# Prompt attention: first-block scores as paired high/low key products, with the split key, value and probability buffers laid out again and the sample-query copies and a wait moved

A Trainium2 kernel in raw Bass, reviewed for correctness before it was run.

## The reference

~~~python
import functools
import jax, jax.numpy as jnp
from jax import lax
import numpy as np
D_MODEL = 1024
BATCH = 1
SEQ = 256
DEPTH = 2
DEC_BATCH = 8
DEC_SEQ = 1
PAST_LEN = 1024
PAGE_SIZE = 128
N_A_LAYERS = DEPTH // 2
N_B_LAYERS = DEPTH - N_A_LAYERS
CHUNK = 128
D_SGU = 2 * D_MODEL
SGU_GROUPS = 8
SGU_GROUP_DIM = D_SGU // SGU_GROUPS
N_HEADS = 16
QK_NOPE_DIM = 128
QK_ROPE_DIM = 64
V_HEAD_DIM = 128
Q_LORA_RANK = 384
KV_LORA_RANK = 256
ROPE_THETA = 10000.0
D_FF = -(-8 * D_MODEL // (3 * 256)) * 256
ATTN_SCALE = (QK_NOPE_DIM + QK_ROPE_DIM) ** -0.5
EPS = 1e-6
Q_BLOCK = 128
kernel_name = "yoco_chunk_sgu_mla_decoder_step"
def rmsnorm(x, g):
    xf = x.astype(jnp.float32)
    y = xf * lax.rsqrt(jnp.mean(xf * xf, axis=-1, keepdims=True) + EPS)
    return (y * g.astype(jnp.float32)).astype(x.dtype)
def rope(x, pos):
    inv = ROPE_THETA ** (-jnp.arange(0, QK_ROPE_DIM, 2, dtype=jnp.float32) / QK_ROPE_DIM)
    ang = pos[:, None] * inv[None, :]
    ang = ang.reshape((ang.shape[0],) + (1,) * (x.ndim - 3) + (ang.shape[1],))
    cos, sin = jnp.cos(ang), jnp.sin(ang)
    x1, x2 = jnp.split(x.astype(jnp.float32), 2, axis=-1)
    return jnp.concatenate([x1 * cos - x2 * sin, x2 * cos + x1 * sin], axis=-1).astype(x.dtype)
def swiglu(h, w_in, w_out):
    g, u = jnp.split(h @ w_in, 2, axis=-1)
    return (jax.nn.silu(g) * u) @ w_out
def chunk_sgu(h, w_in, v_norm, w_s, b_s, w_out):
    z = jax.nn.gelu(h @ w_in)
    u, v = jnp.split(z, 2, axis=-1)
    v = rmsnorm(v, v_norm)
    B, L, _ = v.shape
    Lp = -(-L // CHUNK) * CHUNK
    vp = jnp.pad(v, ((0, 0), (0, Lp - L), (0, 0)))
    vc = vp.reshape(B, Lp // CHUNK, CHUNK, SGU_GROUPS, SGU_GROUP_DIM)
    ws = w_s * jnp.tril(jnp.ones((CHUNK, CHUNK), dtype=w_s.dtype))
    mixed = jnp.einsum('gts,bcsgd->bctgd', ws, vc) + jnp.transpose(b_s)[:, :, None]
    mixed = mixed.reshape(B, Lp, D_SGU)[:, :L]
    return (u * mixed) @ w_out, v
def shared_kv(h, norm_g, w_dkv, lat_norm, pos):
    ckr = rmsnorm(h, norm_g) @ w_dkv
    c = rmsnorm(ckr[..., :KV_LORA_RANK], lat_norm)
    kr = rope(ckr[..., KV_LORA_RANK:], pos)
    return c, kr
def mla_query(hn, w_dq, q_norm, w_uq, w_uk, pos):
    B, L, _ = hn.shape
    cq = rmsnorm(hn @ w_dq, q_norm)
    q = (cq @ w_uq).reshape(B, L, N_HEADS, QK_NOPE_DIM + QK_ROPE_DIM)
    q_nope, q_rope = q[..., :QK_NOPE_DIM], q[..., QK_NOPE_DIM:]
    q_rope = rope(q_rope, pos)
    q_lat = jnp.einsum('blhd,chd->blhc', q_nope, w_uk)
    return q_lat, q_rope
def attend_prompt(q_lat, q_rope, c, kr):
    B, L = q_lat.shape[:2]
    qb = min(Q_BLOCK, L)
    nb = L // qb
    ql = q_lat.reshape(B, nb, qb, N_HEADS, KV_LORA_RANK).transpose(1, 0, 2, 3, 4)
    qr = q_rope.reshape(B, nb, qb, N_HEADS, QK_ROPE_DIM).transpose(1, 0, 2, 3, 4)
    kpos = jnp.arange(L)
    def block(args):
        i, qlb, qrb = args
        s = (jnp.einsum('bqhc,bkc->bhqk', qlb, c, preferred_element_type=jnp.float32)
             + jnp.einsum('bqhr,bkr->bhqk', qrb, kr, preferred_element_type=jnp.float32)) * ATTN_SCALE
        qpos = i * qb + jnp.arange(qb)
        s = jnp.where(kpos[None, :] <= qpos[:, None], s, -jnp.inf)
        p = jax.nn.softmax(s, axis=-1).astype(c.dtype)
        return jnp.einsum('bhqk,bkc->bqhc', p, c)
    o = lax.map(block, (jnp.arange(nb), ql, qr))
    return o.transpose(1, 0, 2, 3, 4).reshape(B, L, N_HEADS, KV_LORA_RANK)
def attend_sample(q_lat, q_rope, c_new, kr_new, c_past, kr_past):
    s_past = (jnp.einsum('bqhc,bkc->bhqk', q_lat, c_past, preferred_element_type=jnp.float32)
              + jnp.einsum('bqhr,bkr->bhqk', q_rope, kr_past, preferred_element_type=jnp.float32))
    s_new = (jnp.einsum('bqhc,bkc->bhqk', q_lat, c_new, preferred_element_type=jnp.float32)
             + jnp.einsum('bqhr,bkr->bhqk', q_rope, kr_new, preferred_element_type=jnp.float32))
    n = c_new.shape[1]
    s_new = jnp.where(jnp.tril(jnp.ones((n, n), dtype=bool)), s_new, -jnp.inf)
    s = jnp.concatenate([s_past, s_new], axis=-1) * ATTN_SCALE
    p = jax.nn.softmax(s, axis=-1).astype(c_new.dtype)
    P = c_past.shape[1]
    return (jnp.einsum('bhqk,bkc->bqhc', p[..., :P], c_past)
            + jnp.einsum('bhqk,bkc->bqhc', p[..., P:], c_new))
def trunk(x, pos, attend, norm_mix, sgu_w_in, sgu_v_norm, sgu_w_s, sgu_b_s, sgu_w_out,
          norm_ffn, ffn_w_in, ffn_w_out, kv_norm, w_dkv, kv_latent_norm, w_uk, w_uv,
          w_dq, q_norm, w_uq, w_o, final_norm):
    h = x
    v_rows = []
    c = kr = None
    for l in range(DEPTH):
        hn = rmsnorm(h, norm_mix[l])
        if l < N_A_LAYERS:
            a_out, v = chunk_sgu(hn, sgu_w_in[l], sgu_v_norm[l], sgu_w_s[l], sgu_b_s[l], sgu_w_out[l])
            h = h + a_out
            v_rows.append(v)
        else:
            j = l - N_A_LAYERS
            q_lat, q_rope = mla_query(hn, w_dq[j], q_norm[j], w_uq[j], w_uk, pos)
            o_lat = attend(q_lat, q_rope, c, kr)
            o = jnp.einsum('blhc,chv->blhv', o_lat, w_uv)
            h = h + o.reshape(o.shape[0], o.shape[1], N_HEADS * V_HEAD_DIM) @ w_o[j]
        h = h + swiglu(rmsnorm(h, norm_ffn[l]), ffn_w_in[l], ffn_w_out[l])
        if l == N_A_LAYERS - 1:
            c, kr = shared_kv(h, kv_norm, w_dkv, kv_latent_norm, pos)
    return rmsnorm(h, final_norm), c, kr, jnp.stack(v_rows)
def setup_inputs(seed: int = 0) -> dict:
    key = jax.random.key(seed)
    ks = jax.random.split(key, 26)
    f32 = jnp.float32
    def w(k, shape, fan_in):
        return jax.random.normal(k, shape, f32) * fan_in ** -0.5
    def gain(k, shape):
        return 1.0 + 0.05 * jax.random.normal(k, shape, f32)
    n_pages = PAST_LEN // PAGE_SIZE
    n_used = DEC_BATCH * n_pages
    n_phys = n_used + max(1, n_used // 4)
    perm = jax.random.permutation(ks[3], n_phys)[:n_used]
    page_table = perm.reshape(DEC_BATCH, n_pages).astype(jnp.int32)
    return {
        "x_prompt": jax.random.normal(ks[0], (BATCH, SEQ, D_MODEL), f32),
        "x_sample": jax.random.normal(ks[1], (DEC_BATCH, DEC_SEQ, D_MODEL), f32),
        "cache_kv_latent": jax.random.normal(ks[2], (n_phys, PAGE_SIZE, KV_LORA_RANK), f32),
        "cache_k_rope": jax.random.normal(ks[4], (n_phys, PAGE_SIZE, QK_ROPE_DIM), f32),
        "page_table": page_table,
        "norm_mix": gain(ks[5], (DEPTH, D_MODEL)),
        "sgu_w_in": w(ks[6], (N_A_LAYERS, D_MODEL, 2 * D_SGU), D_MODEL),
        "sgu_v_norm": gain(ks[7], (N_A_LAYERS, D_SGU)),
        "sgu_w_s": 0.5 * w(ks[8], (N_A_LAYERS, SGU_GROUPS, CHUNK, CHUNK), CHUNK),
        "sgu_b_s": 1.0 + 0.1 * jax.random.normal(ks[9], (N_A_LAYERS, SGU_GROUPS, CHUNK), f32),
        "sgu_w_out": w(ks[10], (N_A_LAYERS, D_SGU, D_MODEL), D_SGU),
        "norm_ffn": gain(ks[11], (DEPTH, D_MODEL)),
        "ffn_w_in": w(ks[12], (DEPTH, D_MODEL, 2 * D_FF), D_MODEL),
        "ffn_w_out": w(ks[13], (DEPTH, D_FF, D_MODEL), D_FF),
        "kv_norm": gain(ks[14], (D_MODEL,)),
        "w_dkv": w(ks[15], (D_MODEL, KV_LORA_RANK + QK_ROPE_DIM), D_MODEL),
        "kv_latent_norm": gain(ks[16], (KV_LORA_RANK,)),
        "w_uk": w(ks[17], (KV_LORA_RANK, N_HEADS, QK_NOPE_DIM), KV_LORA_RANK),
        "w_uv": w(ks[18], (KV_LORA_RANK, N_HEADS, V_HEAD_DIM), KV_LORA_RANK),
        "w_dq": w(ks[19], (N_B_LAYERS, D_MODEL, Q_LORA_RANK), D_MODEL),
        "q_norm": gain(ks[20], (N_B_LAYERS, Q_LORA_RANK)),
        "w_uq": w(ks[21], (N_B_LAYERS, Q_LORA_RANK, N_HEADS * (QK_NOPE_DIM + QK_ROPE_DIM)), Q_LORA_RANK),
        "w_o": w(ks[22], (N_B_LAYERS, N_HEADS * V_HEAD_DIM, D_MODEL), N_HEADS * V_HEAD_DIM),
        "final_norm": gain(ks[23], (D_MODEL,)),
    }
def reference(x_prompt, x_sample, cache_kv_latent, cache_k_rope, page_table,
              norm_mix, sgu_w_in, sgu_v_norm, sgu_w_s, sgu_b_s, sgu_w_out,
              norm_ffn, ffn_w_in, ffn_w_out, kv_norm, w_dkv, kv_latent_norm, w_uk, w_uv,
              w_dq, q_norm, w_uq, w_o, final_norm):
    params = (norm_mix, sgu_w_in, sgu_v_norm, sgu_w_s, sgu_b_s, sgu_w_out,
              norm_ffn, ffn_w_in, ffn_w_out, kv_norm, w_dkv, kv_latent_norm, w_uk, w_uv,
              w_dq, q_norm, w_uq, w_o, final_norm)
    pos_p = jnp.arange(x_prompt.shape[1], dtype=jnp.float32)
    y_prompt, kv_latent_prompt, k_rope_prompt, _ = trunk(x_prompt, pos_p, attend_prompt, *params)
    n_seq, n_pages = page_table.shape
    c_past = cache_kv_latent[page_table].reshape(n_seq, n_pages * PAGE_SIZE, KV_LORA_RANK)
    kr_past = cache_k_rope[page_table].reshape(n_seq, n_pages * PAGE_SIZE, QK_ROPE_DIM)
    pos_s = jnp.arange(x_sample.shape[1], dtype=jnp.float32) + PAST_LEN
    attend_s = functools.partial(attend_sample, c_past=c_past, kr_past=kr_past)
    y_sample, kv_latent_sample, k_rope_sample, sgu_v_sample = trunk(x_sample, pos_s, attend_s, *params)
    return (y_prompt, y_sample, kv_latent_prompt, k_rope_prompt, kv_latent_sample, k_rope_sample, sgu_v_sample)
_drawn_inputs = setup_inputs
def setup_inputs(seed=0):
    import zlib
    import numpy as np
    out = dict(_drawn_inputs(seed))
    spreads = {}
    factors = {'q_norm': 8.0}
    for name, (base, spread) in spreads.items():
        noise = np.random.default_rng([zlib.crc32(name.encode()), seed]).standard_normal(out[name].shape)
        drawn = base * np.exp(spread * noise) if base else spread * noise
        out[name] = __import__('jax').numpy.asarray(drawn.astype(out[name].dtype))
    for name, factor in factors.items():
        out[name] = (out[name] * factor).astype(out[name].dtype)
    return out
~~~

## The kernel before

This version passed the check below.

Parts that the change does not touch are left out, as marked.

~~~python
from contextlib import ExitStack
import numpy as np
import concourse.bass as bass
from concourse import mybir
F32 = mybir.dt.float32
F32R = mybir.dt.float32r
I32 = mybir.dt.int32
ACT = mybir.ActivationFunctionType
ALU = mybir.AluOpType
AX = mybir.AxisListType.X
P = 128
D = 1024
NP_, NS = 256, 8
T = NP_ + NS
KD = D // P
DS = 2048
KS = DS // P
GROUPS = 8
FF = 2816
KF = FF // P
H = 16
PAIRS = H // 2
LAT, ROPE, NOPE = 256, 64, 128
KL = LAT // P
QR = 384
KQ = QR // P
PAGES, PHYS = 8, 80
KEYT = LAT + ROPE
PAGE = KEYT + LAT
BUFS = 3
SCALE = float((NOPE + ROPE) ** -0.5)
EPS = 1e-6
NEG = -3.0e38
PAST = 1024
THETA = 10000.0
BLK = 8
SLAB = BLK * P
RING = 4
AHEAD = 3
BANKS = 4
FO = 3
X2_AT = 24736
STAGES = {}
# ... lines 44 to 50 left out
SLABS = _s
NORMS = [("mix0", D, KD), ("v", DS, KS), ("ffn0", D, KD), ("mix1", D, KD), ("q", QR, KQ), ("lat", LAT, KL),
         ("ffn1", D, KD), ("final", D, KD)]
NQ = {name: q for q, (name, _, _) in enumerate(NORMS)}
ACC0 = [sum(n for _, _, n in NORMS[:q]) for q in range(len(NORMS))]
SQ0 = [sum(n for _, _, n in NORMS[:q]) for q in range(len(NORMS))]
STEPS = 2
WARM = 12
def wait(eng, sem, c, i=0, k=0):
    if isinstance(i, int):
        if c + k * i > 0:
            eng.wait_ge(sem, c + k * i)
    else:
        eng.wait_ge(sem, i * k + c if k else c)
def build(nc, xT, w_stream, w_uv, gains, v_gain, lat_gain, q_gain, wsT, ws00_in, bs, cosT, sinT, w_ukT, pages, table,
          y_out, c_out, kr_out, v_out):
    with ExitStack() as ctx:
        def sb(name, shape, dt=F32, c=ctx):
            return c.enter_context(nc.sbuf_tensor(name, shape, dt))
        def sem(name):
            return ctx.enter_context(nc.semaphore(name))
        ps = ctx.enter_context(nc.psum_tensor("ps", [P, 8, 512], F32))
# ... lines 73 to 92 left out
        G = {"mix0": 0, "mix1": 1, "ffn0": 2, "ffn1": 3, "kv": 4, "final": 5}
# ... lines 94 to 122 left out
            f_end = sb("f_end", [P, 1], c=f)
        with ExitStack() as g:
            x2_gap = sb("x2_gap", [P, X2_AT], c=g)
            x2hi = sb("x2hi", [P, KD, T], F32R, g)
            x2lo = sb("x2lo", [P, KD, T], F32R, g)
        ohi = sb("ohi", [P, H, T], F32R)
        olo = sb("olo", [P, H, T], F32R)
        qrb = sb("qrb", [P, H, NP_], F32R)
        cT = sb("cT", [P, KL, T])
        kr = sb("kr", [P, T])
        cThi = sb("cThi", [P, KL, NP_], F32R)
        cTlo = sb("cTlo", [P, KL, NP_], F32R)
        krhi = sb("krhi", [P, NP_], F32R)
        krlo = sb("krlo", [P, NP_], F32R)
        pg = sb("pg", [P, BUFS, PAGES, PAGE])
        qsl = sb("qsl", [P, KL, NS, H])
        qsr = sb("qsr", [P, 2, NS, H])
        qns = sb("qns", [P, H, NS])
        swap = work[:, 6, 0:P]
        def parts(x):
            x = x.rearrange("p a b -> p (a b)")
            return (x[:, 0:3 * T].rearrange("p (a b) -> p a b", a=3),
                    x[:, 0:2 * NP_].rearrange("p (a b) -> p a b", a=2),
                    x[:, 3 * T:3 * T + 6 * P].rearrange("p (a b) -> p a b", a=2),
                    x[:, 3 * T + 6 * P:3 * T + 6 * P + 2 * NP_].rearrange("p (a b) -> p a b", a=2))
        cqhi, vhi, pthi, khi = parts(xhi[:])
        cqlo, vlo, ptlo, klo = parts(xlo[:])
        acc = ps[:, 5, 0:T]
        Rq = tt[:, 2, :]
        pr = tt[:].rearrange("p a t -> p (a t)")[:, 0:6 * P].rearrange("p (e k) -> p e k", e=2)
        ps_ = sq[:].rearrange("p a t -> p (a t)")[:, 0:2 * P]
        pT = sq[:].rearrange("p a t -> p (a t)")[:, 2 * P:4 * P].rearrange("p (b k) -> p b k", b=2)
        flat = work[:].rearrange("p a t -> p (a t)")
        os_ = flat[:, 0:NS * LAT].rearrange("p (s c) -> p s c", s=NS)
        qlt = flat[:, 0:4 * LAT].rearrange("p (a c) -> p a c", a=4)
        qrs = flat[:, 7 * T:7 * T + PAIRS * NS].rearrange("p (a s) -> p a s", a=PAIRS)
        last_pages = pg[:, BUFS - 1].rearrange("p g k -> p (g k)")
        ukT = last_pages[:, 0:H * LAT].rearrange("p (h c) -> p h c", h=H)
        uvraw = last_pages[:, 0:H * LAT].rearrange("p (h v) -> p h v", v=P)
# ... lines 162 to 198 left out
        swap_done, cqr_done, lat_done, cqs_done, cqhi_done, cqlo_done, krs_done, krsin_done, krswap_done, krsum_done, kr_done, krhi_done, krlo_done = map(
            sem, ("swap_done", "cqr_done", "lat_done", "cqs_done", "cqhi_done", "cqlo_done", "krs_done", "krsin_done", "krswap_done", "krsum_done", "kr_done", "krhi_done",
                  "krlo_done"))
        gqs_done, c_done, ct_done, cthi_done, ctlo_done, zero_done = map(
            sem, ("gqs_done", "c_done", "ct_done", "cthi_done", "ctlo_done", "zero_done"))
        q_done, qnhi_done, qlow_done, rope_cos, rope_sin, rope_swap, qr_done, qrhi_done, qrlo_done = map(
            sem, ("q_done", "qnhi_done", "qlow_done", "rope_cos", "rope_sin", "rope_swap", "qr_done", "qrhi_done", "qrlo_done"))
        qns_done, qrs_done, qsr_done, ql_done, qla_done, qlb_done, qlt_done, qsla_done, qslb_done = map(
            sem, ("qns_done", "qrs_done", "qsr_done", "ql_done", "qla_done", "qlb_done", "qlt_done", "qsla_done",
                  "qslb_done"))
        k_done, khi_done, klo_done, vhi_done, vlo_done = map(
            sem, ("k_done", "khi_done", "klo_done", "vhi_done", "vlo_done"))
        sc_done, max_done, nm_done, exp_done, ri_done, pn_done, pt_done, pthi_done, ptlo_done = map(
            sem, ("sc_done", "max_done", "nm_done", "exp_done", "ri_done", "pn_done", "pt_done", "pthi_done", "ptlo_done"))
        pv_done, ohi_done, olo_done = map(sem, ("pv_done", "ohi_done", "olo_done"))
        ssc_done, snm_done, sexp_done, spt_done, ptc_done, spv_done, os_done = map(
            sem, ("ssc_done", "snm_done", "sexp_done", "spt_done", "ptc_done", "spv_done", "os_done"))
        new_done, nst_done, nsn_done, cns_done, wz_done, mn_done, dd_done, ww_done, sum_step, wt_done = map(
            sem, ("new_done", "nst_done", "nsn_done", "cns_done", "wz_done", "mn_done", "dd_done", "ww_done",
                  "sum_step", "wt_done"))
        wnd_done, wtt_done, selw_done, ol_done, olc_done, olt_done, ols_done, uvs_done, ov_done, ovt_done, ohis_done, olos_done = map(
            sem, ("wnd_done", "wtt_done", "selw_done", "ol_done", "olc_done", "olt_done", "ols_done", "uvs_done", "ov_done", "ovt_done",
                  "ohis_done", "olos_done"))
        y_done, hg_done = map(sem, ("y_done", "hg_done"))
        XB = (6, 7, 4, 5)
        LATER = 11
        X0 = {"mix0": 0, "ffn0": KD, "mix1": 2 * KD, "ffn1": 4 * KD}
        QA_S, QA_N = STAGES["qa"]
        PR_S = STAGES["pr"][0]
        WO_S = STAGES["wo"][0]
        MID = (0, 2, 3, 4, 6, 7, None, None)
        END = (1, None, None, 5, None, None, None, None)
        JOIN = 5
        CATCH = (6, 10)
        ahead_of = lambda u_: None if u_ - 1 in CATCH else 3 - sum(u_ > c for c in CATCH)
        FIRST_WO, WO_BANK = 8, 7
# ... lines 235 to 309 left out
        def _(pool):
# ... lines 311 to 326 left out
            pool.memset(ident[:], 0.0).then_inc(const_done, 1)
            pool.memset(mask[:], 0.0).then_inc(const_done, 1)
            pool.memset(off_diag[:], 0.0).then_inc(const_done, 1)
            pool.memset(on_diag[:], 1.0).then_inc(const_done, 1)
# ... lines 331 to 371 left out
        def _(act):
# ... lines 373 to 476 left out
            act.wait_ge(sum_done, q + 1)
            act.activation(yv[:], ps[:, 4, 0:NS + 2], ACT.Abs_reciprocal_sqrt, bias=eps[:, 0:1], scale=1.0 / DS).then_inc(root_done, 1)
            split(KS + 1 + AHEAD)
            def mixing_high(half):
                for c in range(2):
                    act.activation(wsboth[:, c, 4 * half:4 * half + 4, 0], wsraw[:, 4 * half:4 * half + 4], ACT.Copy,
                                   scale=Rv[:, NS + c:NS + c + 1]).then_inc(wshi_done, 1)
            act.wait_ge(wsm_done, 1)
            act.wait_ge(rms_ready, q + 1)
# ... lines 486 to 549 left out
            for d in range(KQ):
                act.wait_ge(cqs_done, d + 1)
                act.activation(cqhi[:, d, :], ps[:, d, 0:T], ACT.Copy, scale=gq[:, d, :]).then_inc(cqhi_done, 1)
            act.wait_ge(lat_done, 2)
            square(NQ["lat"], 1, ps[:, 7, 0:T])
# ... lines 555 to 559 left out
            def turned_queries(p):
                act.wait_ge(qr_done, p + 1)
                act.activation(qrs[:, p, :], turned_bank(p)[:, NP_:T], ACT.Copy).then_inc(qrs_done, 1)
                for e in range(2):
                    r = slice(64 * e, 64 * e + 64)
                    act.activation(qrb[r, 2 * p + e, :], turned_bank(p)[r, 0:NP_], ACT.Copy).then_inc(qrhi_done, 1)
            def queries(p, done):
                for e in range(2):
                    x = 3 * p + 1 + e
                    wait_query(act, x)
                    act.activation(qns[:, 2 * p + e, :], ps[:, 1 + e, NP_:T], ACT.Copy).then_inc(qns_done, 1)
                    act.activation(ohi[:, 2 * p + e, :], ps[:, 1 + e, 0:T], ACT.Copy).then_inc(qnhi_done, 1)
                    done = splits_up_to(min(QA_S + KQ * x // BLK + AHEAD + 1, PR_S + AHEAD), done)
                return done
            done = queries(0, QA_S + AHEAD)
            root("lat")
            act.wait_ge(krsum_done, 1)
            act.activation(krhi[:], ps[:, 5, 0:NP_], ACT.Copy).then_inc(krhi_done, 1)
            act.activation(kr[:], ps[:, 5, 0:T], ACT.Copy).then_inc(kr_done, 1)
            done = queries(1, done)
            table(ACT.Exp)
            for g in range(1, PAIRS // 2):
                turned_queries(2 * g - 2)
                turned_queries(2 * g - 1)
                done = queries(2 * g, done)
                if g == 2:
                    act.wait_ge(c_done, KL)
                    act.activation(cThi[:], ps[:, 6:8, 0:NP_], ACT.Copy).then_inc(cthi_done, 1)
                done = queries(2 * g + 1, done)
                if g == 2:
                    act.activation(cT[:], ps[:, 6:8, 0:T], ACT.Copy).then_inc(ct_done, 1)
            def keys_high(p):
                act.wait_ge(k_done, p + 1)
                act.wait_ge(sc_done, 2 * p)
                act.activation(khi, key_views(4), ACT.Copy).then_inc(khi_done, 1)
            def values_high(p):
                act.wait_ge(slab_used, PR_S + p + 1)
                act.wait_ge(pv_done, p)
                act.activation(vhi, key_views(1), ACT.Copy).then_inc(vhi_done, 1)
            def exponentials(p, e):
                act.wait_ge(nm_done, 2 * p + e + 1)
                for part, (lo, hi_) in enumerate(((0, P), (P, 3 * P))):
                    act.activation(pr[:, e, lo:hi_], pr[:, e, lo:hi_], ACT.Exp, bias=nmh[:, e, part:part + 1],
                                   accum_out=rsh[:, e, part:part + 1]).then_inc(exp_done, 1)
            def turned_high(p, e):
                act.wait_ge(pt_done, 2 * p + e + 1)
                act.wait_ge(pv_done, p)
                act.activation(pthi[:, e, :], ps[:, 2 + e, 0:3 * P], ACT.Copy).then_inc(pthi_done, 1)
            def heads_high(p):
                act.wait_ge(pv_done, p + 1)
                act.activation(ohi[:, 2 * p:2 * p + 2, 0:NP_], key_views(0), ACT.Copy).then_inc(ohi_done, 1)
            def sample_exponentials(s):
                act.wait_ge(snm_done, s + 1)
                act.wait_ge(spt_done, s)
                act.activation(ps_, ps[:, 5, 0:2 * P], ACT.Exp, bias=nms[:, s:s + 1],
                               accum_out=rss[:, s:s + 1]).then_inc(sexp_done, 1)
            def sample_turned(s):
                act.wait_ge(spt_done, s + 1)
                act.wait_ge(spv_done, s)
                act.activation(pT, key_views(6)[:, :, 0:P], ACT.Copy).then_inc(ptc_done, 1)
            def sample_out(s):
                act.wait_ge(spv_done, s + 1)
                act.activation(os_[:, s, :], ps[:, 7, 0:LAT], ACT.Copy).then_inc(os_done, 1)
            turned_queries(PAIRS - 2)
            keys_high(0)
            turned_queries(PAIRS - 1)
            act.wait_ge(ql_done, 1)
            act.activation(qlt[:, 0:2, :], key_views(6), ACT.Copy).then_inc(qla_done, 1)
            for p in range(PAIRS):
                exponentials(p, 0)
                if p == 0:
                    act.wait_ge(qlt_done, 1)
                    act.activation(qsl[:, 0].rearrange("p s (g j) -> p s g j", j=4),
                                   ps[:, 6, :].rearrange("p (g j s) -> p s g j", g=4, j=4)[:, 0:NS],
                                   ACT.Copy).then_inc(qsla_done, 1)
                if p and END[p - 1] is not None:
                    sample_turned(END[p - 1])
                exponentials(p, 1)
                if p == PAIRS - 1:
                    act.wait_ge(uvs_done, 1)
                    act.activation(ov, ps[:, 6, :], ACT.Copy).then_inc(ov_done, 1)
                if p == PAIRS - 1:
                    act.wait_ge(ovt_done, 1)
                    act.activation(ohi[:, :, NP_:T], ps[:, 4, :].rearrange("p (h s) -> p h s", h=H)[:, :, 0:NS],
                                   ACT.Copy).then_inc(ohis_done, 1)
                values_high(p)
                if p and END[p - 1] is not None:
# ... lines 647 to 672 left out
        def _(dve):
            def lo_of(out, full, hi):
                return dve.tensor_tensor(out, full, hi.bitcast(F32), ALU.subtract)
            def add_square(q, m, i=0, k=0):
# ... lines 677 to 684 left out
                if last:
                    wait(dve, sum_done, q)
                dve.tensor_tensor(total[:] if last else acc, acc, sq[:, m % 2, :], ALU.add).then_inc(acc_done, 1)
            def inverse_root(name, R):
                refined(NQ[name], ps[:, 4, 0:T], yr[:], R[:])
# ... lines 690 to 701 left out
            def scaled(out, n, R, i=0, k=0, src=None):
                return dve.tensor_tensor(out, ps[:, n % BANKS, 0:T], R[:], ALU.mult).then_inc(psum_read, 1)
            def prepare(name, m, i=0, k=0):
                at = i * k + m if k else m
# ... lines 706 to 723 left out
            def first_low(m):
                dve.wait_ge(xhi_done, m + 1)
                lo_of(xlo[:, m, :], ps[:, XB[m % 4], 0:T], xhi[:, m, :]).then_inc(xlo_done, 1)
            first_scaled(0)
            first_low(0)
# ... lines 729 to 786 left out
            dve.tensor_tensor(by_group(mbs[:]), by_group(mbs[:]), bsb[:, :, 0:1].broadcast_to([P, GROUPS, 2 * NS]),
                              ALU.add).then_inc(mbs_done, 1)
            dve.wait_ge(mbs_done, 2)
            scaled_u(2, 0)
            def parts_added(u_, i):
# ... lines 792 to 796 left out
                dve.scalar_tensor_tensor(out=low, in0=below, scalar=gv[:, at, :],
                                         in1=bsb[:, i * 2 + u_ // 2, :].unsqueeze(1).broadcast_to([P, 2, P]),
                                         op0=ALU.mult, op1=ALU.add).then_inc(mixl_done, 1)
                wait(dve, mixl_done, u_ + 1, i, 4)
                dve.scalar_tensor_tensor(out=mixed, in0=mixed, scalar=gv[:, at, :], in1=low, op0=ALU.mult,
                                         op1=ALU.add).then_inc(mixr_done, 1)
                wait(dve, mixr_done, u_ + 1, i, 4)
                dve.tensor_copy(ps[:, bank, NP_:T], mbs[:, at, :]).then_inc(mbc_done, 1)
# ... lines 805 to 810 left out
            def gated_low(u_, i):
                at = i * 4 + u_
                wait(dve, ghi_done, u_ + 1, i, 4)
                lo_of(glo[:, at, :], ps[:, 4 + u_ % 4, 0:T], ghi[:, at, :]).then_inc(glo_done, 1)
            def u_chunk(u_):
                ahead = ahead_of(u_)
# ... lines 817 to 827 left out
            def residual(stage, name, per):
                s0, n0 = STAGES[stage]
                def chunk(m, i, k):
# ... lines 831 to 833 left out
                    dve.tensor_tensor(h[:, at, :], ps[:, bank, 0:T], h[:, at, :],
                                      ALU.add).then_inc(psum_read, 1)
                    prepare(name, m, i, k)
                for m in range(KD):
                    chunk(m, 0, 0)
            def ffn_in(layer):
                s0, n0 = STAGES[f"fi{layer}"]
                A0 = KF * layer
                def pair(w, i):
# ... lines 843 to 851 left out
                    wait(dve, ahi_done, A0 + w + 1, i, 2)
                    lo_of(alo[:, i * 2 + w, :], up, ahi[:, i * 2 + w, :]).then_inc(alo_done, 1)
                inverse_root(f"ffn{layer}", Ra)
                if layer == 0:
# ... lines 856 to 902 left out
            dve.wait_ge(krs_done, 1)
            dve.wait_ge(cqlo_done, KQ)
            dve.tensor_tensor(Ra, kp, sinb, ALU.mult).then_inc(krsin_done, 1)
            dve.tensor_tensor(tt[:, 0, :], kp, cosb, ALU.mult).then_inc(psum_read, KQ + 3)
            def keys_turned():
                dve.wait_ge(krswap_done, 1)
                dve.wait_ge(psum_read, QA_N)
                dve.tensor_tensor(ps[:, 5, 0:T], ps[:, 5, 0:T], tt[:, 0, :], ALU.add).then_inc(krsum_done, 1)
            def keys_turned_low():
                dve.wait_ge(krsum_done, 1)
                kr_ready(dve)
                dve.wait_ge(krhi_done, 1)
                lo_of(krlo[:], ps[:, 5, 0:NP_], krhi[:]).then_inc(krlo_done, 1)
            def latents(c):
                dve.wait_ge(rms_ready, NQ["lat"] + 1)
                chunk = ps[:, 6 + c, 0:T]
                dve.scalar_tensor_tensor(out=chunk, in0=chunk, scalar=gl[:, c, :], in1=Rc, op0=ALU.mult,
                                         op1=ALU.mult).then_inc(c_done, 1)
            def latents_low():
                dve.wait_ge(cthi_done, 1)
                dve.wait_ge(ct_done, 1)
                dve.wait_ge(c_done, KL)
                lo_of(cTlo[:], ps[:, 6:8, 0:NP_], cThi[:]).then_inc(ctlo_done, 1)
            def query_rope(p):
                wait_query(dve, 3 * p)
# ... lines 928 to 932 left out
            def query_low(p, e):
                dve.wait_ge(qnhi_done, 2 * p + e + 1)
                lo_of(olo[:, 2 * p + e, :], ps[:, 1 + e, 0:T], ohi[:, 2 * p + e, :]).then_inc(qlow_done, 1)
            def query_turned(p):
                dve.wait_ge(rope_cos, p + 1)
                dve.wait_ge(rope_swap, p + 1)
                dve.tensor_tensor(turned_bank(p), turned_bank(p), sq[:, p % 2, :], ALU.add).then_inc(qr_done, 1)
            def query_turned_low(p):
                for e in range(2):
                    dve.wait_ge(qrhi_done, 2 * p + e + 1)
                    r, other = slice(64 * e, 64 * e + 64), slice(64 - 64 * e, 128 - 64 * e)
                    lo_of(qrb[other, 2 * p + e, :], turned_bank(p)[r, 0:NP_], qrb[r, 2 * p + e, :]).then_inc(qrlo_done, 1)
            query_rope(0)
            query_low(0, 0)
# ... lines 947 to 976 left out
            def keys_low(p):
                dve.wait_ge(khi_done, p + 1)
                dve.wait_ge(sc_done, 2 * p)
                lo_of(klo, key_views(4), khi).then_inc(klo_done, 1)
            keys_low(0)
            query_turned_low(PAIRS - 1)
# ... lines 983 to 985 left out
            for z in range(2):
                for e in range(2):
                    dve.tensor_copy(qsr[64 * z:64 * z + 64, z].rearrange("p s (a e) -> p a s e", e=2)[:, :, :, e],
                                    qrs[64 * e:64 * e + 64]).then_inc(qsr_done, 1)
            def values_low(p):
                dve.wait_ge(vhi_done, p + 1)
                dve.wait_ge(pv_done, p)
                lo_of(vlo, key_views(1), vhi).then_inc(vlo_done, 1)
            def maximum(p, e):
                dve.wait_ge(sc_done, 2 * p + e + 1)
                if p:
                    dve.wait_ge(pt_done, 2 * p + e - 1)
                for part, (lo, hi_) in enumerate(((0, P), (P, 3 * P))):
                    dve.tensor_tensor_reduce(out=pr[:, e, lo:hi_], in0=ps[:, 2 + e, lo:hi_], in1=mask[:, lo:hi_], scale=1.0,
                                             scalar=NEG, op0=ALU.add, op1=ALU.max,
                                             accum_out=mxh[:, e, part:part + 1]).then_inc(max_done, 1)
                dve.wait_ge(max_done, 2 * (2 * p + e) + 2)
                dve.tensor_scalar(nmh[:, e, :], mxh[:, e, :], -1.0, None, ALU.mult).then_inc(nm_done, 1)
            def normal(p, e):
                dve.wait_ge(exp_done, 2 * (2 * p + e) + 2)
                dve.reciprocal(rih[:, e, :], rsh[:, e, :]).then_inc(ri_done, 1)
                dve.wait_ge(ri_done, 2 * p + e + 1)
                for part, (lo, hi_) in enumerate(((0, P), (P, 3 * P))):
                    dve.tensor_scalar(pr[:, e, lo:hi_], pr[:, e, lo:hi_], rih[:, e, part:part + 1], None,
                                      ALU.mult).then_inc(pn_done, 1)
            def turned_low(p, e):
                dve.wait_ge(pthi_done, 2 * p + e + 1)
                dve.wait_ge(pv_done, p)
                lo_of(ptlo[:, e, :], ps[:, 2 + e, 0:3 * P], pthi[:, e, :]).then_inc(ptlo_done, 1)
            def heads_low(p):
                dve.wait_ge(ohi_done, p + 1)
                lo_of(olo[:, 2 * p:2 * p + 2, 0:NP_], key_views(0), ohi[:, 2 * p:2 * p + 2, 0:NP_]).then_inc(olo_done, 1)
            def sample_maximum(s):
                dve.wait_ge(ssc_done, s + 1)
                dve.tensor_reduce(nms[:, s:s + 1], ps[:, 5, 0:2 * P], AX, ALU.max, negate=True).then_inc(snm_done, 1)
            maxima, sums = (ps[0:NS, 5, x * P:(x + 1) * P].rearrange("p (j h) -> p j h", j=4)[:, :, 0:H] for x in (1, 2))
            def differences():
# ... lines 1023 to 1026 left out
                dve.tensor_tensor(nst, ps[0:NS, 5, 0:P].rearrange("p (s h) -> p s h", s=NS), off_diag[:],
                                  ALU.add).then_inc(nst_done, 1)
                dve.tensor_reduce(mn, maxima.rearrange("p j h -> p h j"), AX, ALU.min).then_inc(mn_done, 1)
                dve.wait_ge(nst_done, 1)
                dve.tensor_reduce(nsn, nst.rearrange("p s h -> p h s"), AX, ALU.max, negate=True).then_inc(nsn_done, 1)
                dve.wait_ge(nsn_done, 1)
                dve.wait_ge(mn_done, 1)
# ... lines 1034 to 1038 left out
            def weights():
                dve.wait_ge(ww_done, 1)
                dve.tensor_tensor(lw, sums, ww[:, 0:4, :], ALU.mult).then_inc(sum_step, 1)
                dve.wait_ge(sum_step, 1)
                dve.tensor_reduce(l4, lw.rearrange("p j h -> p h j"), AX, ALU.add).then_inc(sum_step, 1)
                dve.wait_ge(sum_step, 2)
                dve.tensor_tensor(ll, l4, ww[:, 4, :], ALU.add).then_inc(sum_step, 1)
                dve.wait_ge(sum_step, 3)
                dve.reciprocal(rr, ll).then_inc(sum_step, 1)
# ... lines 1048 to 1051 left out
                                  ALU.mult).then_inc(wt_done, 1)
                dve.wait_ge(sum_step, 5)
                dve.tensor_tensor(wnd, on_diag[:], wn.unsqueeze(1).broadcast_to([NS, NS, H]), ALU.mult).then_inc(wnd_done, 1)
            def spread():
                dve.wait_ge(wtt_done, 1)
                dve.tensor_tensor(selw, strips[:].unsqueeze(1).broadcast_to([P, NS, H]),
                                  ps[:, 5, 3 * P:3 * P + NS].unsqueeze(2).broadcast_to([P, NS, H]),
                                  ALU.mult).then_inc(selw_done, 1)
            for p in range(PAIRS):
                if p == JOIN + 1:
                    weights()
                maximum(p, 0)
                maximum(p, 1)
                if p == 0:
                    dve.wait_ge(qlt_done, 2)
                    dve.tensor_copy(qsl[:, 1].rearrange("p s (g j) -> p s g j", j=4),
                                    ps[:, 7, :].rearrange("p (g j s) -> p s g j", g=4, j=4)[:, 0:NS]).then_inc(qslb_done, 1)
                if p == JOIN + 1:
                    spread()
                normal(p, 0)
                normal(p, 1)
                if p == PAIRS - 1:
                    dve.wait_ge(ohis_done, 1)
                    lo_of(olo[:, :, NP_:T], ps[:, 4, :].rearrange("p (h s) -> p h s", h=H)[:, :, 0:NS],
                          ohi[:, :, NP_:T]).then_inc(olos_done, 1)
                values_low(p)
                if MID[p] is not None:
                    sample_maximum(MID[p])
                turned_low(p, 0)
                turned_low(p, 1)
# ... lines 1082 to 1101 left out
        def _(pe):
            def passes(out, whi_, wlo_, mhi, mlo, start, stop):
                pe.matmul(out, whi_, mhi, start=start, stop=False)
                pe.matmul(out, whi_, mlo, start=False, stop=False)
                return pe.matmul(out, wlo_, mhi, start=False, stop=stop)
            def main(c, n, blocks, rhs, i=0, ks=0, kn=0, ready=None, part=None, bank_free=True, bank=None):
                if bank_free and (not part or part[0] == 0):
                    wait(pe, psum_read, n - BANKS + 1, i, kn)
# ... lines 1110 to 1120 left out
            def norm_sum(name):
                q = NQ[name]
                wait(pe, rms_ready, q)
                pe.wait_ge(acc_done, ACC0[q] + NORMS[q][2])
                pe.matmul(ps[:, 4, 0:T], ones[:], total[:], start=True, stop=True).then_inc(sum_done, 1)
            x_of = lambda b: (xhi[:, b, :], xlo[:, b, :])
            def x_ready(name, per=1, off=0):
                return lambda b: pe.wait_ge(xlo_done, X0[name] + per * b + off + 1)
            def turn_v(u_, i):
                wait(pe, gelu_done, u_ + 1, i, 4)
# ... lines 1131 to 1216 left out
            gated = lambda b: (ghi[:, b, :], glo[:, b, :])
            g_ready = lambda b: pe.wait_ge(glo_done, b + 1)
            def first_of_so(b0, b1):
                main(*STAGES["so"], KS, gated, ready=g_ready, part=(b0, b1))
# ... lines 1221 to 1232 left out
            def ffn(layer):
# ... lines 1234 to 1244 left out
                out_product(f"fo{layer}", FO, KF, lambda b: (ahi[:, b, :], alo[:, b, :]),
                            lambda b: pe.wait_ge(alo_done, A0 + b + 1),
                            bank_ready=lambda m: pe.wait_ge(alo_done, A0 + KF - 1 + m // 2))
            out_product("so", 2, KS, gated, None, begun=1)
            ffn(0)
# ... lines 1250 to 1282 left out
            def query_swap(p):
# ... lines 1284 to 1286 left out
                elif p == 1:
                    pe.wait_ge(krlo_done, 1)
                    kr_ready(pe)
                else:
                    pe.wait_ge(qrlo_done, 2 * p - 2)
                pe.matmul(turned_bank(p), swap, tt[:, 1 + p % 2, :], start=True, stop=True).then_inc(rope_swap, 1)
            def queries(p):
                for z in range(3):
# ... lines 1295 to 1299 left out
            pe.wait_ge(swap_done, 4)
            pe.matmul(ps[:, 5, 0:T], swap, Ra, start=True, stop=True).then_inc(krswap_done, 1)
            queries(1)
            for p in range(2, PAIRS, 2):
# ... lines 1304 to 1328 left out
                        turn_sample_heads()
                    for c in range(KL):
                        w = slice((4 + 2 * c) * P, (6 + 2 * c) * P)
                        k = slice(kb * P, kb * P + P)
                        last = passes(ps[:, 1, kb * NP_:(kb + 1) * NP_], cThi[:, c, k], cTlo[:, c, k], whi[:, s, w],
                                      wlo[:, s, w], c == 0, c == KL - 1)
                last.then_inc(slab_used, 1)
            def scores(p):
                pe.wait_ge(klo_done, p + 1)
                if p:
                    pe.wait_ge(ptlo_done, 2 * p)
                for e in range(2):
                    for lo, width, q0 in ((0, P, 0), (P, 2 * P, P)):
                        out = ps[:, 2 + e, lo:lo + width]
                        qs = slice(q0, q0 + P)
                        passes(out, ohi[:, 2 * p + e, qs], olo[:, 2 * p + e, qs], khi[:, e, 0:width], klo[:, e, 0:width],
                               True, False)
                        pe.matmul(out, qrb[:, 2 * p + e, qs], krhi[:, 0:width], start=False, stop=False)
                        last = pe.matmul(out, qrb[:, 2 * p + e, qs], krlo[:, 0:width], start=False, stop=True)
                    last.then_inc(sc_done, 1)
            def turn(p, e):
                pe.wait_ge(pn_done, 2 * (2 * p + e) + 2)
                for b in range(3):
                    last = pe.transpose(ps[:, 2 + e, b * P:b * P + P], pr[:, e, b * P:b * P + P], ident[:])
                last.then_inc(pt_done, 1)
            def attend(p):
                if p:
                    pe.wait_ge(olo_done, p)
                pe.wait_ge(vlo_done, p + 1)
                for e in range(2):
                    pe.wait_ge(ptlo_done, 2 * p + e + 1)
                    w = slice(e * P, e * P + P)
                    passes(ps[:, 0, e * NP_:(e + 1) * NP_], vhi[:, 0, w], vlo[:, 0, w], pthi[:, e, 0:NP_],
# ... lines 1362 to 1377 left out
            def turn_sample_queries():
                pe.wait_ge(qla_done, 1)
                pe.wait_ge(qlb_done, 1)
                for c in range(KL):
                    for g in range(4):
                        last = pe.transpose(ps[:, 6 + c, g * P:(g + 1) * P], qlt[:, g, c * P:(c + 1) * P], ident[:])
                    last.then_inc(qlt_done, 1)
            def sample_scores(s):
                b = s % BUFS
                pe.wait_ge(pages_ready[b], 16 * PAGES * (s // BUFS + 1))
                if s == 0:
                    pe.wait_ge(qsla_done, 1)
                    pe.wait_ge(qslb_done, 1)
                    pe.wait_ge(qsr_done, 6)
# ... lines 1392 to 1428 left out
                pe.transpose(ps[0:NS, 5, P:2 * P], nms[:], ident[:])
                pe.transpose(ps[0:NS, 5, 2 * P:3 * P], rss[:], ident[:])
                for c in range(KL):
                    last = pe.transpose(ps[0:NS, 1, c * P:(c + 1) * P], cT[:, c, NP_:T], ident[:])
                last.then_inc(new_done, 1)
            def turn_weights():
                pe.wait_ge(wt_done, 1)
                pe.transpose(ps[:, 5, 3 * P:3 * P + NS], wt.rearrange("p j h -> p (j h)"),
                             ident[0:NS, 0:NS]).then_inc(wtt_done, 1)
            def sample_latents():
                pe.wait_ge(cns_done, 1)
                pe.wait_ge(wnd_done, 1)
                pe.wait_ge(selw_done, 1)
                pe.wait_ge(os_done, NS)
                def new_rows(a, start):
                    for j in range(4):
                        last = pe.matmul(ps[32 * j:32 * j + H, 7, a * LAT:(a + 1) * LAT], wnd[:, 4 * a + j, :], cNs,
                                         start=start, stop=not start)
                    return last
                def past_rows(a, start):
                    for j in range(4):
                        pe.matmul(ps[32 * j:32 * j + H, 7, a * LAT:(a + 1) * LAT], selw[:, 4 * a + j, :],
                                  os_[:, 4 * a + j, :], start=start, stop=not start)
                new_rows(0, True)
                past_rows(0, False)
                past_rows(1, True)
                last = new_rows(1, False)
                last.then_inc(ol_done, 1)
            def turn_latents():
                pe.wait_ge(olc_done, 1)
                for c in range(KL):
                    for a in range(2):
                        last = pe.transpose(ps[:, 5, (2 * c + a) * P:(2 * c + a + 1) * P],
                                            olt[:, a * LAT + c * P:a * LAT + (c + 1) * P], ident[:])
                last.then_inc(olt_done, 1)
            def sample_heads():
                pe.wait_ge(ptc_done, NS)
# ... lines 1466 to 1481 left out
            def first_of_wo(b0, b1):
                main(*STAGES["wo"], KS, headed, ready=lambda b: pe.wait_ge(olo_done, b // 2 + 1), part=(b0, b1),
                     bank_free=False, bank=WO_BANK)
            pe.wait_ge(ctlo_done, 1)
# ... lines 1486 to 1489 left out
            pe.wait_ge(qrlo_done, H - 2)
            pe.wait_ge(krlo_done, 1)
            for p in range(PAIRS):
                scores(p)
# ... lines 1494 to 1533 left out
            pe.wait_ge(sq_done, SQ0[q] + KD)
            pe.matmul(ps[:, 4, 0:T], ones[:], sq[:, (KD - 1) % 2, :], start=False, stop=True).then_inc(sum_done, 1)
def _slabs(w, per_chunk):
    K, M = w.shape
# ... lines 1538 to 1542 left out
def kernel(**inputs):
# ... lines 1544 to 1603 left out
    args = [nc.dram_tensor(k, a.shape, mybir.dt.from_np(a.dtype), kind="ExternalInput").ap() for k, a in arrays.items()]
    args += [nc.dram_tensor(k, shape, F32, kind="ExternalOutput").ap() for k, shape in outs.items()]
# ... lines 1606 to 1614 left out
~~~

## The change

For the first 128 prompt queries, the change issues the products with the high and low key parts as one 256-column matmul. It writes them to columns 0:128 and 384:512 of the score bank, and VectorE adds the two parts together with the mask. To give one moving operand over both parts, `khi`/`klo` become halves of `kboth` in `xhi`, `krhi`/`krlo` become halves of `krboth`, and the values move to `xlo`. The copies of the turned sample queries into `qsl` are issued earlier, and `sample_latents` starts its new-row matmuls before it waits for `selw`.

~~~diff
--- before.py
+++ after.py
@@ -131,23 +131,22 @@
         cT = sb("cT", [P, KL, T])
         kr = sb("kr", [P, T])
         cThi = sb("cThi", [P, KL, NP_], F32R)
         cTlo = sb("cTlo", [P, KL, NP_], F32R)
-        krhi = sb("krhi", [P, NP_], F32R)
-        krlo = sb("krlo", [P, NP_], F32R)
+        krboth = sb("krboth", [P, 2, NP_], F32R)
         pg = sb("pg", [P, BUFS, PAGES, PAGE])
         qsl = sb("qsl", [P, KL, NS, H])
         qsr = sb("qsr", [P, 2, NS, H])
         qns = sb("qns", [P, H, NS])
+        krhi, krlo = krboth[:, 0], krboth[:, 1]
         swap = work[:, 6, 0:P]
-        def parts(x):
-            x = x.rearrange("p a b -> p (a b)")
-            return (x[:, 0:3 * T].rearrange("p (a b) -> p a b", a=3),
-                    x[:, 0:2 * NP_].rearrange("p (a b) -> p a b", a=2),
-                    x[:, 3 * T:3 * T + 6 * P].rearrange("p (a b) -> p a b", a=2),
-                    x[:, 3 * T + 6 * P:3 * T + 6 * P + 2 * NP_].rearrange("p (a b) -> p a b", a=2))
-        cqhi, vhi, pthi, khi = parts(xhi[:])
-        cqlo, vlo, ptlo, klo = parts(xlo[:])
+        halves = lambda x: x.rearrange("p (a k) -> p a k", a=2)
+        flat_hi, flat_lo = (x[:].rearrange("p a b -> p (a b)") for x in (xhi, xlo))
+        cqhi, cqlo = (x[:, 0:3 * T].rearrange("p (a b) -> p a b", a=3) for x in (flat_hi, flat_lo))
+        kboth = flat_hi[:, 0:4 * NP_].rearrange("p (l a k) -> p l a k", l=2, a=2)
+        khi, klo = kboth[:, 0], kboth[:, 1]
+        vhi, vlo = (halves(flat_lo[:, x * 2 * NP_:(x + 1) * 2 * NP_]) for x in range(2))
+        pthi, ptlo = (halves(x[:, 4 * NP_:4 * NP_ + 6 * P]) for x in (flat_hi, flat_lo))
         acc = ps[:, 5, 0:T]
         Rq = tt[:, 2, :]
         pr = tt[:].rearrange("p a t -> p (a t)")[:, 0:6 * P].rearrange("p (e k) -> p e k", e=2)
         ps_ = sq[:].rearrange("p a t -> p (a t)")[:, 0:2 * P]
@@ -207,10 +206,10 @@
             sem, ("qns_done", "qrs_done", "qsr_done", "ql_done", "qla_done", "qlb_done", "qlt_done", "qsla_done",
                   "qslb_done"))
         k_done, khi_done, klo_done, vhi_done, vlo_done = map(
             sem, ("k_done", "khi_done", "klo_done", "vhi_done", "vlo_done"))
-        sc_done, max_done, nm_done, exp_done, ri_done, pn_done, pt_done, pthi_done, ptlo_done = map(
-            sem, ("sc_done", "max_done", "nm_done", "exp_done", "ri_done", "pn_done", "pt_done", "pthi_done", "ptlo_done"))
+        sc_done, scl_done, max_done, nm_done, exp_done, ri_done, pn_done, pt_done, pthi_done, ptlo_done = map(
+            sem, ("sc_done", "scl_done", "max_done", "nm_done", "exp_done", "ri_done", "pn_done", "pt_done", "pthi_done", "ptlo_done"))
         pv_done, ohi_done, olo_done = map(sem, ("pv_done", "ohi_done", "olo_done"))
         ssc_done, snm_done, sexp_done, spt_done, ptc_done, spv_done, os_done = map(
             sem, ("ssc_done", "snm_done", "sexp_done", "spt_done", "ptc_done", "spv_done", "os_done"))
         new_done, nst_done, nsn_done, cns_done, wz_done, mn_done, dd_done, ww_done, sum_step, wt_done = map(
@@ -573,9 +572,9 @@
                 return done
             done = queries(0, QA_S + AHEAD)
             root("lat")
             act.wait_ge(krsum_done, 1)
-            act.activation(krhi[:], ps[:, 5, 0:NP_], ACT.Copy).then_inc(krhi_done, 1)
+            act.activation(krhi, ps[:, 5, 0:NP_], ACT.Copy).then_inc(krhi_done, 1)
             act.activation(kr[:], ps[:, 5, 0:T], ACT.Copy).then_inc(kr_done, 1)
             done = queries(1, done)
             table(ACT.Exp)
             for g in range(1, PAIRS // 2):
@@ -624,15 +623,13 @@
             keys_high(0)
             turned_queries(PAIRS - 1)
             act.wait_ge(ql_done, 1)
             act.activation(qlt[:, 0:2, :], key_views(6), ACT.Copy).then_inc(qla_done, 1)
+            act.wait_ge(qlt_done, 1)
+            act.activation(qsl[:, 0].rearrange("p s (g j) -> p s g j", j=4),
+                           ps[:, 6, :].rearrange("p (g j s) -> p s g j", g=4, j=4)[:, 0:NS], ACT.Copy).then_inc(qsla_done, 1)
             for p in range(PAIRS):
                 exponentials(p, 0)
-                if p == 0:
-                    act.wait_ge(qlt_done, 1)
-                    act.activation(qsl[:, 0].rearrange("p s (g j) -> p s g j", j=4),
-                                   ps[:, 6, :].rearrange("p (g j s) -> p s g j", g=4, j=4)[:, 0:NS],
-                                   ACT.Copy).then_inc(qsla_done, 1)
                 if p and END[p - 1] is not None:
                     sample_turned(END[p - 1])
                 exponentials(p, 1)
                 if p == PAIRS - 1:
@@ -911,9 +908,9 @@
             def keys_turned_low():
                 dve.wait_ge(krsum_done, 1)
                 kr_ready(dve)
                 dve.wait_ge(krhi_done, 1)
-                lo_of(krlo[:], ps[:, 5, 0:NP_], krhi[:]).then_inc(krlo_done, 1)
+                lo_of(krlo, ps[:, 5, 0:NP_], krhi).then_inc(krlo_done, 1)
             def latents(c):
                 dve.wait_ge(rms_ready, NQ["lat"] + 1)
                 chunk = ps[:, 6 + c, 0:T]
                 dve.scalar_tensor_tensor(out=chunk, in0=chunk, scalar=gl[:, c, :], in1=Rc, op0=ALU.mult,
@@ -994,12 +991,15 @@
             def maximum(p, e):
                 dve.wait_ge(sc_done, 2 * p + e + 1)
                 if p:
                     dve.wait_ge(pt_done, 2 * p + e - 1)
-                for part, (lo, hi_) in enumerate(((0, P), (P, 3 * P))):
-                    dve.tensor_tensor_reduce(out=pr[:, e, lo:hi_], in0=ps[:, 2 + e, lo:hi_], in1=mask[:, lo:hi_], scale=1.0,
-                                             scalar=NEG, op0=ALU.add, op1=ALU.max,
-                                             accum_out=mxh[:, e, part:part + 1]).then_inc(max_done, 1)
+                dve.tensor_tensor(pr[:, e, 0:P], ps[:, 2 + e, 3 * P:4 * P], mask[:, 0:P], ALU.add).then_inc(scl_done, 1)
+                dve.tensor_tensor_reduce(out=pr[:, e, P:3 * P], in0=ps[:, 2 + e, P:3 * P], in1=mask[:, P:3 * P], scale=1.0,
+                                         scalar=NEG, op0=ALU.add, op1=ALU.max,
+                                         accum_out=mxh[:, e, 1:2]).then_inc(max_done, 1)
+                dve.wait_ge(scl_done, 2 * p + e + 1)
+                dve.tensor_tensor_reduce(out=pr[:, e, 0:P], in0=ps[:, 2 + e, 0:P], in1=pr[:, e, 0:P], scale=1.0, scalar=NEG,
+                                         op0=ALU.add, op1=ALU.max, accum_out=mxh[:, e, 0:1]).then_inc(max_done, 1)
                 dve.wait_ge(max_done, 2 * (2 * p + e) + 2)
                 dve.tensor_scalar(nmh[:, e, :], mxh[:, e, :], -1.0, None, ALU.mult).then_inc(nm_done, 1)
             def normal(p, e):
                 dve.wait_ge(exp_done, 2 * (2 * p + e) + 2)
@@ -1060,13 +1060,13 @@
             for p in range(PAIRS):
                 if p == JOIN + 1:
                     weights()
                 maximum(p, 0)
-                maximum(p, 1)
                 if p == 0:
                     dve.wait_ge(qlt_done, 2)
                     dve.tensor_copy(qsl[:, 1].rearrange("p s (g j) -> p s g j", j=4),
                                     ps[:, 7, :].rearrange("p (g j s) -> p s g j", g=4, j=4)[:, 0:NS]).then_inc(qslb_done, 1)
+                maximum(p, 1)
                 if p == JOIN + 1:
                     spread()
                 normal(p, 0)
                 normal(p, 1)
@@ -1337,15 +1337,18 @@
                 pe.wait_ge(klo_done, p + 1)
                 if p:
                     pe.wait_ge(ptlo_done, 2 * p)
                 for e in range(2):
-                    for lo, width, q0 in ((0, P, 0), (P, 2 * P, P)):
-                        out = ps[:, 2 + e, lo:lo + width]
-                        qs = slice(q0, q0 + P)
-                        passes(out, ohi[:, 2 * p + e, qs], olo[:, 2 * p + e, qs], khi[:, e, 0:width], klo[:, e, 0:width],
-                               True, False)
-                        pe.matmul(out, qrb[:, 2 * p + e, qs], krhi[:, 0:width], start=False, stop=False)
-                        last = pe.matmul(out, qrb[:, 2 * p + e, qs], krlo[:, 0:width], start=False, stop=True)
+                    both = ps[:, 2 + e, :].rearrange("p (h k) -> p h k", k=P)[:, 0:4:3]
+                    qs = slice(0, P)
+                    pe.matmul(both, ohi[:, 2 * p + e, qs], kboth[:, :, e, 0:P], start=True, stop=False)
+                    pe.matmul(both[:, 0], olo[:, 2 * p + e, qs], khi[:, e, 0:P], start=False, stop=False)
+                    pe.matmul(both, qrb[:, 2 * p + e, qs], krboth[:, :, 0:P], start=False, stop=True)
+                    out = ps[:, 2 + e, P:3 * P]
+                    qs = slice(P, 2 * P)
+                    passes(out, ohi[:, 2 * p + e, qs], olo[:, 2 * p + e, qs], khi[:, e, :], klo[:, e, :], True, False)
+                    pe.matmul(out, qrb[:, 2 * p + e, qs], krhi, start=False, stop=False)
+                    last = pe.matmul(out, qrb[:, 2 * p + e, qs], krlo, start=False, stop=True)
                     last.then_inc(sc_done, 1)
             def turn(p, e):
                 pe.wait_ge(pn_done, 2 * (2 * p + e) + 2)
                 for b in range(3):
@@ -1437,9 +1440,8 @@
                              ident[0:NS, 0:NS]).then_inc(wtt_done, 1)
             def sample_latents():
                 pe.wait_ge(cns_done, 1)
                 pe.wait_ge(wnd_done, 1)
-                pe.wait_ge(selw_done, 1)
                 pe.wait_ge(os_done, NS)
                 def new_rows(a, start):
                     for j in range(4):
                         last = pe.matmul(ps[32 * j:32 * j + H, 7, a * LAT:(a + 1) * LAT], wnd[:, 4 * a + j, :], cNs,
@@ -1449,8 +1451,9 @@
                     for j in range(4):
                         pe.matmul(ps[32 * j:32 * j + H, 7, a * LAT:(a + 1) * LAT], selw[:, 4 * a + j, :],
                                   os_[:, 4 * a + j, :], start=start, stop=not start)
                 new_rows(0, True)
+                pe.wait_ge(selw_done, 1)
                 past_rows(0, False)
                 past_rows(1, True)
                 last = new_rows(1, False)
                 last.then_inc(ol_done, 1)
~~~

## The check

The check is the build for the chip, then a run in the instruction-level simulator with its race detector on. The run must end, and the outputs must be finite and agree with the reference within bounds. The ways it can end:

A. it passes
B. a data race: two accesses to the same memory (SBUF, PSUM or DRAM) that nothing orders, a PSUM bank conflict among them
C. a semaphore race: a wait that different increments can meet, or an increment or clear that is not ordered with a wait and can change what the wait sees
D. deadlock or hang: instructions wait on each other for ever, whether the build finds the cycle, the simulator stops, or the run times out
E. NaN or inf turns up in an output or on the way
F. wrong values: finite, but they differ from the reference by more than the check allows
G. a read of memory that was never written or still holds another tile's data, or an access out of bounds
H. the build refuses the kernel: no space, an operand or instruction that the hardware rules do not allow, or a check of the builder such as low-precision accumulation
I. the chip stops the program with an error

## The review, before the run

**Layout of the split buffers.** With T = 264, `xhi` and `xlo` hold 2112 columns each.
- In `xhi`, `khi` is 0:512, `klo` 512:1024 and `pthi` 1024:1792.
- In `xlo`, `vhi` is 0:512, `vlo` 512:1024 and `ptlo` 1024:1792.
- No two of these overlap, and the shapes [P,2,256] and [P,2,384] are as before. `krboth` takes the bytes that `krhi` and `krlo` took, so later allocations do not move.

**New aliasing with the compressed queries.** `cqhi` and `cqlo` are columns 0:792, so `khi` and part of `klo` now land on `cqhi`.
- `keys_high(0)` waits `act.wait_ge(k_done, p + 1)`. Keys need `cThi`/`cTlo`, and PE reaches them after `pe.wait_ge(ctlo_done, 1)`, which follows the query loop in program order. All PE reads of `cqhi` are then complete.
- `klo` follows `khi_done`. `vhi` on `cqlo` waits `slab_used, PR_S + p + 1`, also a PE increment after the queries.
- The DVE read of `cqhi` is ordered through `cqlo_done`, then PE.

**Reuse across pairs.**
- `keys_high` and `keys_low` wait `sc_done, 2 * p`, so scores of pair p-1 have read `kboth`.
- Values and turned probabilities wait `pv_done, p`.
- The ffn1 writes into `xhi`/`xlo` come after the complete `wo` product of the first output chunk, hence after the last `attend`.

**Score banks.** `[:, 0:4:3]` picks blocks 0 and 3, giving a [P,2,128] output inside one 512-column bank. `kboth[:, :, e, 0:P]` and `krboth[:, :, 0:P]` have the same shape.
- The first matmul has start=True and sets the bits on both blocks. `olo`·`khi` then accumulates in block 0 only, and the rope product accumulates in both with stop=True.
- The later start=True on P:3P clears bits across the bank but not data, and nothing accumulates into blocks 0 or 3 afterwards. The Trainium skill's PSUM page states that rule.
- Block 0 plus block 3 is exactly the old five-product sum.
- The next pair's write waits `ptlo_done, 2 * p`, which DVE issues after `maximum` has read block 3.

**`maximum`.** The first `tensor_tensor` writes the low part plus mask into `pr[:, e, 0:P]`.
- `wait_ge(scl_done, 2 * p + e + 1)` orders the same-engine read that follows. One increment per (p, e) meets that count.
- `max_done` still rises by two per head, against `2 * (2 * p + e) + 2`. The order of the two `mxh` columns does not matter.
- `pr` is free because of `pt_done, 2 * p + e - 1`.
- Each instruction has one PSUM input. In-place `out`/`in1` is exact element by element. The mask is added once, so −3e38 does not double.

**Moved `qsl` copies.** ACT now waits `qlt_done` before `exponentials(0, 0)`, and DVE before `maximum(0, 1)`.
- PE's `turn_sample_queries` needs `qla_done`, issued before ACT's wait, and `qlb_done`. The old DVE order needed `qlt_done` 2 before any `normal`, so PE must already turn the sample queries before `turn(0, 0)`.
- Among the visible lines, nothing PE does up to that point needs an exponential or a maximum, so no cycle appears.
- Bank 6 is read at count 1 and bank 7 at count 2, as before.

**`sample_latents`.** `new_rows(0, True)` reads `wnd` and `cNs` and writes bank 7. Waits on `wnd_done`, `cns_done` and `os_done` still precede it. `selw` is first read in `past_rows`, after the moved wait.

**Build.** One semaphore is added. The visible lists hold about 85 names, against the 256 on the core, of which some are reserved. Strided outputs and multi-dimensional moving operands stay within one bank and 256 columns.

**Least trust.** The `kboth` overlay on `cqhi` depends on the exact place of `keys(0)` in the PE stream, which is among the omitted lines. An omitted view of `xhi`/`xlo` columns 512:792 would also matter. The `ctlo_done` wait and the old layout make both unlikely.

Chances: A 88%, B 4%, C 1%, D 2%, E 0.5%, F 1.5%, G 1%, H 2%, I 0%.

Forecast: A

## The result

The version passed the check. It also gave the right result on a Trainium2 chip.

## An earlier try

An earlier version of this change failed with a data race:

~~~text
PsumBankConflict: PSUM bank conflict (core 0): PE WRITE(ps) and the earlier Activation READ(ps) both use PSUM bank 7, partitions 0-31, and nothing orders them: the earlier instruction is Activation instruction #511 and engine PE is only synchronized with Activation instructions through #510. Two engines may not access one 2048-byte PSUM bank within the same 32-partition quadrant at the same time, reads included and whether or not their bytes overlap (here partitions 0-127 on Activation and 0-15 on PE): the bank is one single-ported RAM per partition and the hardware does not arbitrate. On trn2 the NEFF runs to completion and NRT reports TRAINIUM_NC_ERROR_TYPE_PSUM_COLLISION (NRT_EXEC_COMPLETED_WITH_ERR, code 1004), a colliding read can return corrupted data and a colliding Activation or DVE write is mostly dropped; measured for every pairing of a PE write, an Activation read or write and a DVE read or write in one block, clean across quadrants and across banks. Order the two with a semaphore wait, or put them on different banks. (neuron-cc's scheduler fences such pairs, in a pass concourse does not run; Tile serializes the accesses to each PSUM bank.)
[cut]
~~~

From that version to this one:

~~~diff
--- before.py
+++ after.py
@@ -1435,30 +1435,30 @@
                     last = pe.transpose(ps[0:NS, 1, c * P:(c + 1) * P], cT[:, c, NP_:T], ident[:])
                 last.then_inc(new_done, 1)
             def turn_weights():
                 pe.wait_ge(wt_done, 1)
                 pe.transpose(ps[:, 5, 3 * P:3 * P + NS], wt.rearrange("p j h -> p (j h)"),
                              ident[0:NS, 0:NS]).then_inc(wtt_done, 1)
             def sample_latents():
                 pe.wait_ge(cns_done, 1)
                 pe.wait_ge(wnd_done, 1)
+                pe.wait_ge(os_done, NS)
                 def new_rows(a, start):
                     for j in range(4):
                         last = pe.matmul(ps[32 * j:32 * j + H, 7, a * LAT:(a + 1) * LAT], wnd[:, 4 * a + j, :], cNs,
                                          start=start, stop=not start)
                     return last
                 def past_rows(a, start):
                     for j in range(4):
                         pe.matmul(ps[32 * j:32 * j + H, 7, a * LAT:(a + 1) * LAT], selw[:, 4 * a + j, :],
                                   os_[:, 4 * a + j, :], start=start, stop=not start)
                 new_rows(0, True)
                 pe.wait_ge(selw_done, 1)
-                pe.wait_ge(os_done, NS)
                 past_rows(0, False)
                 past_rows(1, True)
                 last = new_rows(1, False)
                 last.then_inc(ol_done, 1)
             def turn_latents():
                 pe.wait_ge(olc_done, 1)
                 for c in range(KL):
                     for a in range(2):
                         last = pe.transpose(ps[:, 5, (2 * c + a) * P:(2 * c + a + 1) * P],
~~~

## Which parts matter

Each of these was run through the same check:

- the change without its part at lines 628 to 915 (from `for p in range(PAIRS):`) of the kernel before: passed the check
- the change without its part at lines 998 to 1064 (from `for part, (lo, hi_) in enumerate(((0, P), (P, 3 * P))):`) of the kernel before: failed with a data race ("RaceCondition: Single-core race (core 0) / WRITE(mxh) without proper synchronization with prior op READ(mxh) which is DVE instruction #436, but this WRITE is only synchronized with DVE instructions through #435. / Prior Instruction I-3876 : DVE TensorScalarPtr wait:S[max_done]>=4 out=[dt.float32@nmh_set+2:[[4, 128], [1, 2]]] in=[dt.float32@mxh_set+2:[[4, 128], [1, 2]], -1] op0=AluOpType.mult reverse0=False op1=AluOpType.bypass reverse1=False apply_transpose=False is_tensor_scalar_addr=False is_scalar_tensor_tensor=False is_tensor_tensor_scan=False negate")
- the change without its part at lines 1069 to 1347 (from `if p == JOIN + 1:`) of the kernel before: read memory that it had not written, or went out of bounds ("RuntimeError: Attempt to read data for psum tensor ps (id: 1) accessed memory that's uninitialized")

## Why

**Bank 7 in `sample_latents`.** This is the place that failed in the earlier try. `new_rows(0, True)` needs only `wnd` and `cNs` as data, but it writes PSUM bank 7. ScalarE reads that bank in `sample_out`: `act.activation(os_[:, s, :], ps[:, 7, 0:LAT], ACT.Copy).then_inc(os_done, 1)`.

`pe.wait_ge(os_done, NS)` therefore covers the data of `os_` and also the release of bank 7. The earlier try put it after `new_rows(0, True)`. The tool reported a PE write of bank 7, partitions 0-31, unordered against an Activation read, with PE synchronized one Activation instruction short.

The shown difference between the two versions is only the place of this wait. That points to the last `sample_out` as the reader, although the report does not name its line. `selw_done` can move because `selw` is first read in `past_rows`, and `spread`, which raises it, reads bank 5 and not bank 7.

**Scores and their accumulation.** `both` covers columns 0:128 and 384:512 of bank 2 + e.
- Block 0 receives `ohi·khi`, `olo·khi` and `qrb·krhi`.
- Block 3 receives `ohi·klo` and `qrb·krlo`.
- Their sum is the five products of the version before.

The second group, on P:3P, opens with start=True only after the group in `both` has had its last matmul. The Trainium skill's page "PSUM — Partial Sum Buffer" says such a start clears the bits of the whole bank and leaves the data. Had the second group's first matmul been issued in the middle of the first, later products would have overwritten the partial sums. That slip was not run.

**Writer and reader of block 3.** Without the part at lines 1069 to 1347, the old `scores` never writes block 3, while the new `maximum` reads `ps[:, 2 + e, 3 * P:4 * P]`. That run stopped on an uninitialized read of `ps`. The message does not name the reader, and that run also lacks every call of `maximum(p, 1)`, because the call's new place belongs to this part. In the full change `sc_done` rises on the last matmul of each head, and `dve.wait_ge(sc_done, 2 * p + e + 1)` orders the read.

**VectorE in `maximum`.** The first instruction writes `pr[:, e, 0:P]` and a later one on the same engine reads it. `dve.wait_ge(scl_done, 2 * p + e + 1)` orders them, with one increment per (p, e) in that order. The page "VectorE: DVE Perf Modes" of the Trainium skill says that the DRAIN does not make a same-engine read-after-write safe; the stale reads it measured were between two consecutive ops, and it says that one intervening DVE op, as stands here, removes them. A run without this wait is not shown.

**What the race on `mxh` proves.** The run without lines 998 to 1064 keeps the old `maximum(p, 1)` call and also the new one that belongs to the next part, so it calls `maximum(p, 1)` twice per pair. The reported prior instruction waits `max_done` >= 4 and writes `nmh_set+2`, which is p = 0, e = 1: 2 * (2 * 0 + 1) + 2 = 4. The second call then writes `mxh` with nothing ordering it after that read.

In the full change the next write of the same columns follows `dve.wait_ge(pt_done, 2 * p + e - 1)`. For p = 0 no such wait exists, and none is needed for a single call. This run does not test the sum of the two halves.

**Moved `qsl` copies.** The run without lines 628 to 915 leaves ScalarE's copy inside the loop and passes. So the earlier place of that copy is not needed for correctness, and the pass of the full change shows that it closes no cycle.

**Overlay of `kboth` on `cqhi`.** `k_done`, `khi_done` and `sc_done` order the visible writes. The place of `keys(0)` in the PE stream is among the lines left out. The race-free pass is what settles it, and it does not tell which wait carries the order.

## On a chip

This version also gave the right result on a Trainium2 chip, so here the simulator's pass was borne out; that rests on the stated result. A good result does not by itself show that no narrow timing window exists. Nothing shown speaks to speed.

## The review in hindsight

The forecast of A was right. The step closest to the real danger was: "Waits on `wnd_done`, `cns_done` and `os_done` still precede it." The wait on `os_done` before `new_rows(0, True)` is what separates this version from the try that raced on bank 7.

The review did not say why that wait must stay. `new_rows` reads no `os_`, so judged by data alone the wait looks free to move with `selw_done`. The missing link was `sample_out`, which reads `ps[:, 7, 0:LAT]` and raises `os_done`. Naming that reader would have given the reason for that wait.

The place given the least trust, `kboth` over `cqhi`, held. Much of that order lies in lines left out, so doubt there was fair.

The account of `both`, with "Block 0 plus block 3 is exactly the old five-product sum", and of `scl_done` agrees with the pass. The review also noted that the next pair's scores wait for VectorE's read of block 3; the uninitialized read in the run without the new `scores` fits the other half of that pairing, that block 3 must be written before it is read.

## What to carry to other kernels

When a wait is moved past an instruction, check what that instruction writes as well as what it reads: a semaphore raised by a copy out of PSUM can also be what releases the bank, and a new write in the same bank and quadrant can collide with the copy even if it never touches the copied data. When a reader starts using a new part of a PSUM bank, check that the matmuls of the same change write it before the first read. A helper that relies on waits from the preceding trip has no such guard between two calls in the same trip, so count how often it is called in each trip.
